# A change to a kernel

A Trainium2 kernel in Tile for eight cores. Each change is traced through the code before it is run; then its result is given, and at the end why.

## The inputs

From the reference program:

~~~python
D_MODEL = 1024
BATCH = 1
SEQ = 256
DEPTH = 2
CHUNK = 64
D_MIX = D_MODEL
N_SUB = 3
EPS = 1e-6
D_FF = ((8 * D_MODEL // 3 + 127) // 128) * 128
M_HEADS = 4
M_DQK = D_MODEL // 16
M_DV = D_MODEL // 8
M_WIDTH = M_HEADS * M_DV
GATE_CAP = 15.0
CONV_WIDTH = D_MODEL // 4
CONV_K = 3
A_HEADS = 4
A_KV_HEADS = 2
A_GROUP = A_HEADS // A_KV_HEADS
A_DH = D_MODEL // 16
A_WIDTH = A_HEADS * A_DH
WINDOW = 128
WIN_CHUNKS = WINDOW // CHUNK
N_BUCKETS = 32
MAX_DISTANCE = 128
SPLIT_SIZES = (M_HEADS * M_DQK, M_HEADS * M_DQK, M_WIDTH, M_HEADS, M_HEADS, M_WIDTH,
               CONV_WIDTH, CONV_WIDTH, CONV_WIDTH,
               A_HEADS * A_DH, A_KV_HEADS * A_DH, A_KV_HEADS * A_DH)
P_IN = sum(SPLIT_SIZES)
kernel_name = 'hybrid_mlstm_conv_swa_block'
_drawn_inputs = setup_float32
def setup_float32(seed: int = 0) -> dict:
    key = jax.random.key(0)
    ks = jax.random.split(key, 18)
    f32 = jnp.float32
    D = D_MODEL
    def nrm(k, shape, scale):
        return jax.random.normal(k, shape, f32) * scale
    return {
        'x': nrm(ks[0], (BATCH, SEQ, D), 1.0),
        'c': nrm(ks[1], (BATCH, D), 1.0),
        'ada_w': nrm(ks[2], (DEPTH, D, N_SUB * 3 * D), 0.5 * D ** -0.5),
        'ada_b': nrm(ks[3], (DEPTH, N_SUB * 3 * D), 0.01),
        'norm_pre': 1.0 + nrm(ks[4], (DEPTH, N_SUB, D), 0.05),
        'norm_post': 1.0 + nrm(ks[5], (DEPTH, N_SUB, D), 0.05),
        'ffn_w_gate': nrm(ks[6], (DEPTH, 2, D, D_FF), D ** -0.5),
        'ffn_w_up': nrm(ks[7], (DEPTH, 2, D, D_FF), D ** -0.5),
        'ffn_w_down': nrm(ks[8], (DEPTH, 2, D_FF, D), D_FF ** -0.5),
        'w_in': nrm(ks[9], (DEPTH, D, P_IN), D ** -0.5),
        'mlstm_igate_bias': nrm(ks[10], (DEPTH, M_HEADS), 0.1),
        'mlstm_fgate_bias': jnp.linspace(3.0, 6.0, M_HEADS, dtype=f32)[None, :]
                            + nrm(ks[11], (DEPTH, M_HEADS), 0.1),
        'mlstm_head_norm': 1.0 + nrm(ks[12], (DEPTH, M_WIDTH), 0.05),
        'conv_w': nrm(ks[13], (DEPTH, CONV_K, CONV_WIDTH), CONV_K ** -0.5),
        'attn_sinks': nrm(ks[14], (DEPTH, A_HEADS), 0.5),
        'rel_bias_table': nrm(ks[15], (N_BUCKETS, A_HEADS), 0.5),
        'w_out': nrm(ks[16], (DEPTH, D_MIX, D), D_MIX ** -0.5),
    }
def setup_float32(seed=0):
    import zlib
    import numpy as np
    out = dict(_drawn_inputs(seed))
    spreads = {}
    factors = {'mlstm_igate_bias': 64.0, 'attn_sinks': 8.0}
    for name, (base, spread) in spreads.items():
        noise = np.random.default_rng([zlib.crc32(name.encode()), seed]).standard_normal(out[name].shape)
        drawn = base * np.exp(spread * noise) if base else spread * noise
        out[name] = jnp.asarray(drawn.astype(out[name].dtype))
    for name, factor in factors.items():
        out[name] = (out[name] * factor).astype(out[name].dtype)
    return out
def setup_inputs():
    return {k: jnp.asarray(v).astype(jnp.bfloat16) for k, v in setup_float32(0).items()}
~~~

## The kernel

This version passes the check below. Parts that the changes do not touch are left out, as marked.

~~~python
import ml_dtypes
import numpy as np
import concourse.bass as bass
from concourse import mybir
BF = mybir.dt.bfloat16
F32 = mybir.dt.float32
I32 = mybir.dt.int32
A = mybir.AluOpType
AF = mybir.ActivationFunctionType
AX = mybir.AxisListType
RG = [list(range(8))]
EPS = 1e-6
NB = 2
T = 128
DFF = 2816
FS = DFF // 8
FBLK = [(0, 128), (128, 128), (256, 96)]
# ... lines 18 to 21 left out
        "ffn_w_gate": (None, None, None, c),
        "ffn_w_up": (None, None, None, c),
        "ffn_w_down": (None, None, c, None),
        "w_out": (None, c, None),
    }
def _bucket(rel):
    n = np.abs(rel)
    large = 8 + (np.log(np.maximum(n, 1) / 8) / np.log(128 / 8) * 8).astype(np.int32)
    large = np.minimum(large, 15)
    return (rel > 0).astype(np.int32) * 16 + np.where(n < 8, n, large)
def _consts():
    ident = np.eye(128, dtype=np.float32)
    s = np.arange(128)
    tri = np.where(s[:, None] > s[None, :], 1e30, 0.0).astype(np.float32)
    i = np.arange(128)[:, None]
    j = np.arange(256)[None, :]
    kc, qc = j // 64 - 2, i // 64
    amask = np.where((kc == qc) | (kc == qc - 1), 0.0, -1e30).astype(np.float32)
    rel = np.arange(384) - 255
    oh = (np.arange(32)[:, None] == _bucket(rel)[None, :]).astype(np.float32)
    return ident, tri, amask, oh
def kernel(tc, ins, outs):
    nc = tc.nc
    V, S, PE, SP, G = nc.vector, nc.scalar, nc.tensor, nc.sync, nc.gpsimd
    out = outs[0]
    pid = nc.partition_id()
    own = bass.ds(pid * 128, 128)
    from contextlib import ExitStack
    with ExitStack() as es:
        cst = es.enter_context(tc.sbuf_pool(name="cst", bufs=1))
# ... lines 52 to 57 stand in the diff
            return bank("A", 3)
        def pb():
            return bank("B", 2)
        def py_():
            return bank("Y", 2)
        c_id, c_tri, c_am, c_oh = _consts()
        kcst = cst.tile([128, 512], BF, name="kcst")
        ident, trim, am = kcst[:, 0:128], kcst[:, 128:256], kcst[:, 256:512]
        ohb = cst.tile([32, 384], BF, name="ohb")
        ones = cst.tile([128, 128], BF, name="ones")
        o1024 = cst.tile([128, 128], BF, name="o1024")
        o128 = cst.tile([128, 128], BF, name="o128")
        onesf = cst.tile([128, 128], F32, name="onesf")
        zerof = cst.tile([128, 128], F32, name="zerof")
        kc = cst.tile([128, 2], F32, name="kc")
        S.preload_act_table_set("natural_log_exp_and_others")
        V.memset(kc[:, 0:1], EPS)
        V.memset(kc[:, 1:2], 15.0)
        def after(i, *deps):
            for d in deps:
                tc.add_manual_dep(
                    i.ins, d.ins.name,
                    mybir.DependencyInfo(mybir.DependencyClass.Sync, mybir.DependencyReason.DATA),
                    reason="order",
                )
        chain = []
        def load(out, in_):
# ... lines 85 to 96 stand in the diff
            src = ins["ada_w"][l].rearrange("(k p) f -> p k f", p=128)
            for hk in range(2):
                k = slice(hk * 4, hk * 4 + 4)
                load(adw[l][:, i, k], src[:, k, bass.ds(pid * 384 + i * 3072, 384)])
        wg, wu, wd = [], [], []
        for s in range(4):
            wg.append(cst.tile([128, 8, FS], BF, name=f"wg{s}"))
            wu.append(cst.tile([128, 8, FS], BF, name=f"wu{s}"))
            wd.append(cst.tile([128, 3, 1024], BF, name=f"wd{s}"))
        def load_ffn(s):
            l, i = divmod(s, 2)
            for hk in range(2):
                for w, n in ((wg, "ffn_w_gate"), (wu, "ffn_w_up")):
                    k = slice(hk * 4, hk * 4 + 4)
                    load(w[s][:, k], ins[n][l, i].rearrange("(k p) f -> p k f", p=128)[:, k])
            load(wd[s][:, 0:2], ins["ffn_w_down"][l, i, 0:256].rearrange("(k p) f -> p k f", p=128))
            load(wd[s][0:96, 2], ins["ffn_w_down"][l, i, 256:352])
        win = [cst.tile([128, 8, 384], BF, name=f"win{l}") for l in range(2)]
        w8 = [cst.tile([128, 8, 8], BF, name=f"w8{l}") for l in range(2)]
        wo = [cst.tile([128, 1024], BF, name=f"wo{l}") for l in range(2)]
        for l in range(2):
            G.memset(win[l][:, :, 192:256], 0.0)
            G.memset(win[l][:, :, 320:384], 0.0)
        def load_win(l):
            src = ins["w_in"][l].rearrange("(k p) f -> p k f", p=128)
            load(w8[l][:], src[:, :, 1024:1032])
            load(wo[l][:], ins["w_out"][l])
            prev = chain[-3:-1]
            def ld(c0, n, off):
                d = SP.dma_start(out=win[l][:, :, c0:c0 + n], in_=src[:, :, bass.ds(off, n)])
                after(d, *prev)
            with tc.If(pid < 4) as c1:
                ld(0, 64, pid * 64)
                ld(64, 64, pid * 64 + 256)
                ld(128, 128, pid * 128 + 1032)
                ld(256, 128, pid * 128 + 512)
            with c1.Else():
                with tc.If(pid < 6) as c2:
                    ld(0, 128, pid * 128 + (1544 - 512))
                    ld(128, 128, pid * 128 + (1800 - 512))
                    ld(256, 128, pid * 128 + (2056 - 512))
                with c2.Else():
# ... lines 139 to 152 stand in the diff
        gs_b = cst.tile([128, 3, 8], BF, name="gs_b")
        gb = cst.tile([128, 2, 2], F32, name="gb")
        sk = cst.tile([128, 2, 2], F32, name="sk")
# ... lines 156 to 175 stand in the diff
        V.memset(onesf[:], 1.0)
        V.memset(zerof[:], 0.0)
        def sigmoid(o, x, scale=-1.0):
            S.activation(o, x, AF.Exp, scale=scale)
            S.activation(o, o, AF.Ln, bias=1.0)
            S.activation(o, o, AF.Exp, scale=-1.0)
        cT = cst.tile([128, 8], BF, name="cT")
        pt = bank("T", 1, BF)
        PE.transpose(pt[:, 0:8], c8[:], ident[0:8, 0:8])
        cf = wk.tile([128, 2, 8], F32, name="cf")
        V.tensor_scalar(cf[:, 0], pt[:, 0:8], -80.0, None, op0=A.max)
# ... lines 187 to 316 stand in the diff
        Gc = [cst.tile([128, 256], F32, name=f"Gc{l}") for l in range(2)]
        Mx = [cst.tile([128, 256], F32, name=f"Mx{l}") for l in range(2)]
        acol = [cst.tile([128, 2], F32, name=f"acol{l}") for l in range(2)]
        uc = [cst.tile([128, 258], F32, name=f"uc{l}") for l in range(2)]
# ... lines 321 to 350 stand in the diff
            for q in range(2):
                for k in range(8):
                    PE.matmul(pg[:, q * 128:q * 128 + 128], lhsT=wrep[l][:, q, k], rhs=hblk(hT, k), start=k == 0, stop=k == 7)
            p12 = pa()
            for q in range(2):
                for k in range(8):
                    PE.matmul(p12[:, q * 128:q * 128 + 128], lhsT=w[:, k, q * 128:q * 128 + 128], rhs=hblk(hT, k), start=k == 0, stop=k == 7)
            p3 = pa()
# ... lines 359 to 532 stand in the diff
~~~

## The check

Each version is built for the chip and then run in the instruction-level simulator with its race detector on. The run must end, and the outputs must be finite and agree with the reference within bounds. A version can fail by a data race, a semaphore race, a deadlock, NaN or inf, wrong values, a read of memory that it has not written, or a refusal by the build. The simulator fills memory that was never written with NaN and refuses most reads of bytes that still belong to an earlier tile. Tile gives a tile its slot at its first write; tiles of one tag take their slots in the order in which the code first writes them, while other ready work may be reordered; a deadlock over slots is found when the kernel is built.

## Change 1, to the kernel above

~~~diff
--- before.py
+++ after.py
@@ -52,6 +52,8 @@
         wk = es.enter_context(tc.sbuf_pool(name="wk", bufs=2))
         psp = es.enter_context(tc.psum_pool(name="psp", bufs=1))
         drp = nc.dram_tensor("bias_scratch", [2, 128, 384], BF)
+        ET = mybir.EngineType
+        es.enter_context(tc.manual_schedule(engines={ET.PE, ET.Activation, ET.DVE, ET.SP}))
         def bank(tag, bufs, dt=F32):
             return psp.tile([128, 512 if dt == F32 else 1024], dt, name="ps_" + tag, tag=tag, bufs=bufs)
         def pa():
@@ -85,12 +87,12 @@
             d = SP.dma_start(out=out, in_=in_)
             chain.append(d)
             if len(chain) > 6:
-                after(d, chain[-4 if len(chain) < 12 else -3])
+                after(d, chain[-4])
         c8 = cst.tile([8, 128], BF, name="c8")
         k_cst = np.concatenate([c_id, c_tri, c_am], axis=1).astype(ml_dtypes.bfloat16)
         xs = cst.tile([32, 1024], BF, name="xs")
         vr0 = cst.tile([96, 128], BF, name="vr0")
-        vr1 = cst.tile([80, 128], BF, name="vr1")
+        vr1 = cst.tile([72, 128], BF, name="vr1")
         vr2 = cst.tile([72, 128], BF, name="vr2")
         adw = [cst.tile([128, 3, 8, 384], BF, name=f"adw{l}") for l in range(2)]
         def load_ada(l, i):
@@ -139,14 +141,12 @@
                     ld(0, 128, pid * 128 + (2312 - 768))
                     ld(128, 64, pid * 64 + (2568 - 384))
                     ld(256, 64, pid * 64 + (2696 - 384))
-        S.dma_start(out=c8[:], in_=ins["c"].rearrange("a (k p) -> (a k) p", p=128))
+        SP.dma_start(out=c8[:], in_=ins["c"].rearrange("a (k p) -> (a k) p", p=128))
         S.dma_start(out=kcst[:], in_=nc.inline_tensor(k_cst, name="k_cst")[:, :])
+        load_ada(0, 0)
         for b in range(NB):
             S.dma_start(out=xs[b * 16:b * 16 + 16], in_=ins["x"][0, bass.ds(pid * 16 + b * 128, 16)])
-        load_ada(0, 0)
         S.dma_start(out=vr1[0:72], in_=ins["ada_b"][0].rearrange("(k p) -> k p", p=128))
-        S.dma_start(out=vr1[72:74], in_=ins["mlstm_head_norm"][:, bass.ds((pid % 4) * 128, 128)])
-        S.dma_start(out=vr1[74:80], in_=ins["conv_w"].rearrange("l k f -> (l k) f")[:, bass.ds((pid % 2) * 128, 128)])
         S.dma_start(out=vr0[0:48], in_=ins["norm_pre"].rearrange("l s (k p) -> (l s k) p", p=128))
         S.dma_start(out=vr0[48:96], in_=ins["norm_post"].rearrange("l s (k p) -> (l s k) p", p=128))
         load_ffn(0)
@@ -156,20 +156,26 @@
         tb_ = cst.tile([32, 4], BF, name="tb_")
         h4 = pid % 4
         g2 = pid % 2
+        SP.dma_start(out=tb_[:], in_=ins["rel_bias_table"][:, :])
+        SP.dma_start(out=ohb[:], in_=nc.inline_tensor(c_oh.astype(ml_dtypes.bfloat16), name="k_oh")[:, :])
         for j, n in enumerate(("mlstm_igate_bias", "mlstm_fgate_bias", "attn_sinks")):
-            load(gs_b[:, j], ins[n].rearrange("l h -> (l h)").unsqueeze(0).to_broadcast([128, 8]))
-        load(tb_[:], ins["rel_bias_table"][:, :])
-        load(ohb[:], nc.inline_tensor(c_oh.astype(ml_dtypes.bfloat16), name="k_oh")[:, :])
+            SP.dma_start(out=gs_b[:, j], in_=ins[n].rearrange("l h -> (l h)").unsqueeze(0).to_broadcast([128, 8]))
+        vr3 = cst.tile([8, 128], BF, name="vr3")
+        SP.dma_start(out=vr3[0:2], in_=ins["mlstm_head_norm"][:, bass.ds((pid % 4) * 128, 128)])
+        SP.dma_start(out=vr3[2:8], in_=ins["conv_w"].rearrange("l k f -> (l k) f")[:, bass.ds((pid % 2) * 128, 128)])
+        load_ada(0, 1)
         load_win(0)
-        load_ada(0, 1)
-        load_ada(0, 2)
-        load_ffn(1)
-        load(vr2[:], ins["ada_b"][1].rearrange("(k p) -> k p", p=128))
-        for i in range(3):
-            load_ada(1, i)
-        load_ffn(2)
-        load_win(1)
-        load_ffn(3)
+        def loads2():
+            load_ada(0, 2)
+            load_ffn(1)
+        def loads3():
+            SP.dma_start(out=vr2[:], in_=ins["ada_b"][1].rearrange("(k p) -> k p", p=128))
+            load_ada(1, 0)
+            load_ffn(2)
+            load_ada(1, 1)
+            load_win(1)
+            load_ada(1, 2)
+            load_ffn(3)
         V.memset(ones[:], 1.0)
         V.memset(o1024[:], 1.0 / 1024)
         V.memset(o128[:], 1.0 / 128)
@@ -187,130 +193,200 @@
         sigmoid(cf[:, 1], cf[:, 0])
         V.tensor_tensor(cT[:], pt[:, 0:8], cf[:, 1], op=A.mult)
         vc0 = cst.tile([128, 96], F32, name="vc0")
-        vc1 = cst.tile([128, 80], F32, name="vc1")
+        vc1 = cst.tile([128, 72], F32, name="vc1")
+        vc3 = cst.tile([128, 8], F32, name="vc3")
         vc2 = cst.tile([128, 72], F32, name="vc2")
         def vtrans(vc, vr, n):
             p = bank("T", 1, BF)
             PE.transpose(p[:, 0:n], vr[0:n], ident[0:n, 0:n])
             V.tensor_copy(vc[:, 0:n], p[:, 0:n])
-        vtrans(vc0, vr0, 96)
-        for q in (48, 64, 72, 88):
-            V.tensor_scalar(vc0[:, q:q + 8], vc0[:, q:q + 8], 0.5, None, op0=A.mult)
-        vtrans(vc1, vr1, 80)
         av = cst.tile([128, 6, 8], F32, name="av")
         bv = cst.tile([128, 6, 8], F32, name="bv")
         cv = cst.tile([128, 6, 8], F32, name="cv")
-        def gather(dst, src):
-            with tc.collective(replica_groups=RG, shared_outs=[dst], sems=1) as cc:
-                (r,) = cc.sems
-                inc = cc.remote_dma_broadcast_einops(dst, src, remote_sem=r, repeat="R p f -> S p R f")
-                cc.wait_inc(r, inc, acquire=[dst])
-        def alltoall(dst, src):
-            with tc.collective(replica_groups=RG, shared_outs=[dst], sems=1) as cc:
-                (r,) = cc.sems
-                inc = cc.remote_dma_broadcast_einops(dst, src, remote_sem=r, rearrange="R p S f -> S p R f")
-                cc.wait_inc(r, inc, acquire=[dst])
-        def mods(subs):
-            n = len(subs)
-            pm = py_()
-            for x, s in enumerate(subs):
-                l, i = divmod(s, 3)
-                for q in range(3):
-                    col = x * 3 + q
-                    for k in range(8):
-                        i_ = PE.matmul(pm[:, col:col + 1], lhsT=adw[l][:, i, k, q * 128:q * 128 + 128], rhs=cT[:, k:k + 1], start=k == 0, stop=k == 7)
-                        if col == 0 and k == 0 and subs[0] > 0:
-                            after(i_, last[0])
-            ms = wk.tile([128, 3 * n], F32, name=f"ms{subs[0]}", bufs=1)
-            V.tensor_copy(ms[:], pm[:, 0:3 * n])
-            mg = cst.tile([128, 8, 3 * n], F32, name=f"mg{subs[0]}")
-            gather(mg[:], ms[:])
-            for x, s in enumerate(subs):
-                l, i = divmod(s, 3)
-                vb = (vc1, vc2)[l]
-                mm = wk.tile([128, 8, 3], F32, name="mm")
-                V.tensor_tensor(mm[:], mg[:, :, x * 3:x * 3 + 3], vb[:, 24 * i:24 * i + 24].rearrange("p (r f) -> p r f", f=3), op=A.add)
-                m = mm[:].rearrange("p r f -> p (r f)")
-                V.tensor_copy(bv[:, s], m[:, 0:8])
-                V.scalar_tensor_tensor(av[:, s], m[:, 8:16], 1.0, vc0[:, 8 * s:8 * s + 8], op0=A.add, op1=A.mult)
-                V.scalar_tensor_tensor(cv[:, s], m[:, 16:24], 1.0, vc0[:, 48 + 8 * s:56 + 8 * s], op0=A.add, op1=A.mult)
+        def exchange(*xs_):
+            outs_ = [x[0] for x in xs_]
+            with tc.collective(replica_groups=RG, shared_outs=outs_, sems=len(xs_)) as cc:
+                incs = []
+                for (dst, src, kind), r in zip(xs_, cc.sems):
+                    pat = {"repeat": "R p f -> S p R f"} if kind == "ag" else {"rearrange": "R p S f -> S p R f"}
+                    incs.append(cc.remote_dma_broadcast_einops(dst, src, remote_sem=r, **pat))
+                for (dst, src, kind), r, inc in zip(xs_, cc.sems, incs):
+                    cc.wait_inc(r, inc, acquire=[dst])
+        msg = {}
+        def mods_mm(s):
+            l, i = divmod(s, 3)
+            pm = bank("T", 1)
+            for q in range(3):
+                for k in range(8):
+                    PE.matmul(pm[:, q:q + 1], lhsT=adw[l][:, i, k, q * 128:q * 128 + 128], rhs=cT[:, k:k + 1], start=k == 0, stop=k == 7)
+            ms = wk.tile([128, 3], F32, name="ms")
+            V.tensor_copy(ms[:], pm[:, 0:3])
+            mg = wk.tile([128, 8, 3], F32, name="mg")
+            msg[s] = mg
+            return (mg[:], ms[:], "ag")
+        def mods_post(s):
+            l, i = divmod(s, 3)
+            vb = (vc1, vc2)[l]
+            mm = wk.tile([128, 8, 3], F32, name="mm")
+            V.tensor_tensor(mm[:], msg[s][:], vb[:, 24 * i:24 * i + 24].rearrange("p (r f) -> p r f", f=3), op=A.add)
+            m = mm[:].rearrange("p r f -> p (r f)")
+            V.scalar_tensor_tensor(av[:, s], m[:, 8:16], 1.0, vc0[:, 8 * s:8 * s + 8], op0=A.add, op1=A.mult)
+            V.tensor_copy(bv[:, s], m[:, 0:8])
+            V.scalar_tensor_tensor(cv[:, s], m[:, 16:24], 1.0, vc0[:, 48 + 8 * s:56 + 8 * s], op0=A.add, op1=A.mult)
         xT = [cst.tile([128, 8, 16], F32, name=f"xT{b}") for b in range(NB)]
         hsh = [None] * NB
         def bk(v):
             return v.unsqueeze(2).to_broadcast([128, 8, 16])
         def tk(v):
             return v.unsqueeze(1).to_broadcast([128, 8, 16])
-        def rms(src, nm):
+        def sqr(src, nm):
             sq = wk.tile([128, 8, 16], BF, name="sq" + nm)
             S.activation(sq[:], src, AF.Square)
-            p = py_()
+            return sq
+        def stats(sq):
+            p = bank("Y", 2)
             for k in range(8):
                 PE.matmul(p[:, 0:16], lhsT=o1024[:], rhs=sq[:, k], start=k == 0, stop=k == 7)
+            return p
+        def rsq(p, nm):
             r = wk.tile([128, 16], F32, name="rs" + nm)
             S.activation(r[:], p[:, 0:16], AF.Ln, bias=kc[:, 0:1])
             S.activation(r[:], r[:], AF.Exp, scale=-0.5)
             return r
-        def make_h(b, s):
-            xa = wk.tile([128, 8, 16], F32, name="xa")
-            r = rms(xT[b][:], "b")
-            V.tensor_tensor(xa[:], xT[b][:], bk(av[:, s]), op=A.mult)
-            u = wk.tile([128, 8, 16], F32, name="hu")
+        def t816(nm, dt=F32):
+            return wk.tile([128, 8, 16], dt, name=nm)
+        def new_h(b):
+            hsh[b] = wk.tile([128, 8, 16], BF, name=f"hsh{b}")
+        def apply_h(b, s, xa, r):
+            u = t816("hu")
             V.tensor_tensor(u[:], xa[:], tk(r[:]), op=A.mult)
-            hsh[b] = wk.tile([128, 8, 16], BF, name=f"hsh{b}")
             V.tensor_tensor(hsh[b][:], u[:], bk(bv[:, s]), op=A.add)
         ysrc = [None] * NB
-        def P2(b, s):
-            yr = wk.tile([128, 8, 128], BF, name=f"yr{b}", tag=f"rx{b}")
-            alltoall(yr[:], ysrc[b][:])
-            py = py_()
+        def P2(b, s, yr):
+            py = bank("Y", 2)
             for r in range(8):
                 PE.matmul(py[:, 0:128], lhsT=ident, rhs=yr[:, r], start=r == 0, stop=r == 7)
             pyv = py[:, 0:128].rearrange("p (k t) -> p k t", k=8)
-            r1 = rms(pyv, "a")
-            cy = wk.tile([128, 8, 16], F32, name="cy")
+            yield
+            sq = sqr(pyv, "a")
+            cy = t816("cy")
             V.tensor_tensor(cy[:], pyv, bk(cv[:, s]), op=A.mult)
-            tt = wk.tile([128, 8, 16], F32, name="tt")
+            yield
+            p = stats(sq)
+            yield
+            r1 = rsq(p, "a")
+            yield
+            tt = t816("tt")
             V.tensor_tensor(tt[:], cy[:], tk(r1[:]), op=A.mult)
+            yield
             V.tensor_tensor(xT[b][:], xT[b][:], tt[:], op=A.add)
-            if s < 5:
-                make_h(b, s + 1)
-        last = [None]
-        def down(b, blocks, w):
+            yield
+            if s == 5:
+                return
+            sq = sqr(xT[b][:], "b")
+            xa = t816("xa")
+            V.tensor_tensor(xa[:], xT[b][:], bk(av[:, s + 1]), op=A.mult)
+            yield
+            p = stats(sq)
+            yield
+            r = rsq(p, "b")
+            yield
+            apply_h(b, s + 1, xa, r)
+        def drain(z):
+            for _ in z:
+                pass
+        def step(z, n=1):
+            for _ in range(n):
+                next(z, None)
+        def down(b, wt, rhs):
             ys = wk.tile([128, 8, 8, 16], BF, name=f"ys{b}", bufs=1)
             ps = [pb(), pb()]
-            nk = len(blocks)
-            for k, (wt, rhs) in enumerate(blocks):
-                for hb in range(2):
-                    for jj in range(4):
-                        fb = hb * 4 + jj
-                        PE.matmul(ps[hb][:, jj * 128:jj * 128 + 128], lhsT=wt(fb), rhs=rhs, start=k == 0 and jj == 0, stop=k == nk - 1, skip_group_check=True)
             for hb in range(2):
-                dst = ys[:, :, hb * 4:hb * 4 + 4, :].rearrange("p s j i -> p j s i")
-                src = ps[hb][:].rearrange("p (j s i) -> p j s i", j=4, s=8)
-                if hb == 0:
-                    S.copy(dst, src)
-                else:
-                    last[0] = V.tensor_copy(dst, src)
+                for jj in range(4):
+                    fb = hb * 4 + jj
+                    PE.matmul(ps[hb][:, jj * 128:jj * 128 + 128], lhsT=wt(fb), rhs=rhs, start=True, stop=True)
+                evac(ys, ps, hb)
             ysrc[b] = ys[:].rearrange("p s j i -> p s (j i)")
         def hblk(hT, k):
             return hT[:, :, k * 16:k * 16 + 16]
-        def ffn1(b, s, f):
-            hT = wk.tile([128, 8, 128], BF, name=f"hT{b}", tag=f"rx{b}")
-            gather(hT[:], hsh[b][:].rearrange("p k t -> p (k t)"))
+        def ffn1(b, s, f, hT, z):
             act = wk.tile([128, 3, 128], BF, name="act")
-            for j, (o, n) in enumerate(FBLK):
-                p = pa()
-                for q, w in enumerate((wg[f], wu[f])):
-                    for k in range(8):
-                        PE.matmul(p[0:n, q * 128:q * 128 + 128], lhsT=w[:, k, o:o + n], rhs=hblk(hT, k), start=k == 0, stop=k == 7)
-                gc = wk.tile([128, 128], F32, name="gc")
-                V.tensor_scalar(gc[0:n], p[0:n, 0:128], -80.0, None, op0=A.max)
-                sg = wk.tile([128, 128], F32, name="sg")
-                sigmoid(sg[0:n], gc[0:n])
-                gu = wk.tile([128, 128], F32, name="gu")
-                V.tensor_tensor(gu[0:n], gc[0:n], p[0:n, 128:256], op=A.mult)
-                V.tensor_tensor(act[0:n, j], gu[0:n], sg[0:n], op=A.mult)
-            down(b, [((lambda fb, k=k, n=n: wd[f][0:n, k, fb * 128:fb * 128 + 128]), act[0:n, k]) for k, (o, n) in enumerate(FBLK)], None)
+            pg, pu = pa(), pa()
+            def mm(p, w, j):
+                o, n = FBLK[j]
+                for k in range(8):
+                    PE.matmul(p[0:n, j * 128:j * 128 + 128], lhsT=w[:, k, o:o + n], rhs=hblk(hT, k), start=k == 0, stop=k == 7)
+            gc = wk.tile([128, 384], F32, name="gc")
+            sg = wk.tile([128, 384], F32, name="sg")
+            c01, c2 = (slice(0, 128), slice(0, 256)), (slice(0, 96), slice(256, 384))
+            def clamp(c):
+                V.tensor_scalar(gc[c], pg[c], -80.0, None, op0=A.max)
+            def silu(c):
+                V.tensor_tensor(gc[c], gc[c], sg[c], op=A.mult)
+            def sig(c, i):
+                if i == 0:
+                    S.activation(sg[c], gc[c], AF.Exp, scale=-1.0)
+                elif i == 1:
+                    S.activation(sg[c], sg[c], AF.Ln, bias=1.0)
+                else:
+                    S.activation(sg[c], sg[c], AF.Exp, scale=-1.0)
+            actf = act[:].rearrange("p j t -> p (j t)")
+            def prod(c):
+                V.tensor_tensor(actf[c], gc[c], pu[c], op=A.mult)
+            for j in range(3):
+                mm(pg, wg[f], j)
+                if j == 1:
+                    clamp(c01)
+                    sig(c01, 0)
+            clamp(c2)
+            sig(c2, 0)
+            sig(c01, 1)
+            step(z)
+            mm(pu, wu[f], 0)
+            step(z)
+            sig(c01, 2)
+            silu(c01)
+            sig(c2, 1)
+            step(z)
+            step(z)
+            mm(pu, wu[f], 1)
+            sig(c2, 2)
+            step(z)
+            prod(c01)
+            mm(pu, wu[f], 2)
+            step(z)
+            silu(c2)
+            prod(c2)
+            step(z)
+            def w(k):
+                n = FBLK[k][1]
+                return (lambda fb: wd[f][0:n, k, fb * 128:fb * 128 + 128]), act[0:n, k]
+            ys = wk.tile([128, 8, 8, 16], BF, name=f"ys{b}", bufs=1)
+            ps = [pb(), pb()]
+            def dn(hb, k):
+                wt, rhs = w(k)
+                for jj in range(4):
+                    fb = hb * 4 + jj
+                    PE.matmul(ps[hb][:, jj * 128:jj * 128 + 128], lhsT=wt(fb), rhs=rhs, start=k == 0 and jj == 0, stop=k == 2, skip_group_check=True)
+            dn(0, 0)
+            dn(0, 1)
+            dn(1, 0)
+            step(z)
+            step(z)
+            dn(0, 2)
+            evac(ys, ps, 0)
+            dn(1, 1)
+            dn(1, 2)
+            evac(ys, ps, 1)
+            ysrc[b] = ys[:].rearrange("p s j i -> p s (j i)")
+            drain(z)
+        def evac(ys, ps, hb):
+            dst = ys[:, :, hb * 4:hb * 4 + 4, :].rearrange("p s j i -> p j s i")
+            src = ps[hb][:].rearrange("p (j s i) -> p j s i", j=4, s=8)
+            if hb == 0:
+                V.tensor_copy(dst, src)
+            else:
+                S.copy(dst, src)
         wrep = [cst.tile([128, 2, 8, 128], BF, name=f"wrep{l}") for l in range(2)]
         kT = [cst.tile([64, 256], BF, name=f"kT{l}") for l in range(2)]
         vv = [cst.tile([128, 2, 128], BF, name=f"vv{l}") for l in range(2)]
@@ -321,30 +397,35 @@
         akT = [cst.tile([128, 256], BF, name=f"akT{l}") for l in range(2)]
         vz = [cst.tile([128, 2, 192], BF, name=f"vz{l}") for l in range(2)]
         bias = cst.tile([128, 2, 256], F32, name="bias")
+        for l in range(2):
+            G.memset(uc[l][:, 0:2], 0.0)
+            G.memset(vz[l][:], 0.0)
+        bbs = []
+        def bias_out():
+            tb2 = cst.tile([32, 2], BF, name="tb2")
+            V.tensor_copy(tb2[:], tb_[:, bass.ds(g2 * 2, 2)])
+            for h in range(2):
+                p = bank("T", 1)
+                PE.matmul(p[:, 0:384], lhsT=tb2[:, h:h + 1].to_broadcast([32, 128]), rhs=ohb[:], start=True, stop=True)
+                rb = wk.tile([128, 384], BF, name="rb")
+                V.tensor_copy(rb[:], p[:, 0:384])
+                SP.dma_start(out=drp[h], in_=rb[:])
+        def bias_back():
+            for h in range(2):
+                bb = wk.tile([128, 256], BF, name="bb")
+                SP.dma_start(out=bb[:], in_=bass.AP(drp, h * 128 * 384 + 127, [[383, 128], [1, 256]]))
+                bbs.append(bb)
         def mixer_setup():
             for l in range(2):
                 V.tensor_copy(gb[:, l, 0:1], gs_b[:, 0, bass.ds(h4 + 4 * l, 1)])
                 V.tensor_copy(gb[:, l, 1:2], gs_b[:, 1, bass.ds(h4 + 4 * l, 1)])
                 V.tensor_copy(sk[:, l], gs_b[:, 2, bass.ds(g2 * 2 + 4 * l, 2)])
-            tb2 = cst.tile([32, 2], BF, name="tb2")
-            V.tensor_copy(tb2[:], tb_[:, bass.ds(g2 * 2, 2)])
-            for l in range(2):
-                G.memset(uc[l][:, 0:2], 0.0)
-                G.memset(vz[l][:], 0.0)
-            for h in range(2):
-                p = pa()
-                PE.matmul(p[:, 0:384], lhsT=tb2[:, h:h + 1].to_broadcast([32, 128]), rhs=ohb[:], start=True, stop=True)
-                rb = wk.tile([128, 384], BF, name="rb")
-                V.tensor_copy(rb[:], p[:, 0:384])
-                S.dma_start(out=drp[h], in_=rb[:])
-                bb = wk.tile([128, 256], BF, name="bb")
-                src = bass.AP(drp, h * 128 * 384 + 127, [[383, 128], [1, 256]])
-                S.dma_start(out=bb[:], in_=src)
-                V.tensor_tensor(bias[:, h], bb[:], am, op=A.add)
+            vtrans(vc3, vr3, 8)
+            for h in range(2):
+                V.tensor_tensor(bias[:, h], bbs[h][:], am, op=A.add)
         def make_wrep(l):
             for q in range(2):
-                i = V.tensor_copy(wrep[l][:, q], w8[l][:, :, bass.ds(h4 + 4 * q, 1)].to_broadcast([128, 8, 128]))
-                after(i, last[0])
+                V.tensor_copy(wrep[l][:, q], w8[l][:, :, bass.ds(h4 + 4 * q, 1)].to_broadcast([128, 8, 128]))
         def proj(b, l, hT):
             w = win[l]
             pg = pa()
@@ -359,174 +440,252 @@
             for k in range(8):
                 PE.matmul(p3[:, 0:128], lhsT=w[:, k, 256:384], rhs=hblk(hT, k), start=k == 0, stop=k == 7)
             return pg, p12, p3
-        def mlstm(b, l, pg, p12, p3, mx):
+        def mlstm(b, l, pg, p12, p3, mx, z):
             tb = slice(b * 128, b * 128 + 128)
             th = wk.tile([128, 2, 128], F32, name="th")
-            for q in range(2):
+            for q in (1, 0):
                 V.tensor_scalar(th[:, q], pg[:, q * 128:q * 128 + 128], gb[:, l, q:q + 1], -600.0, op0=A.add, op1=A.max)
-            sigmoid(th[:], th[:], scale=-2.0 / 15)
+            S.activation(th[:], th[:], AF.Exp, scale=-2.0 / 15)
+            qT = wk.tile([64, 128], BF, name="qT")
+            V.tensor_copy(qT[:], p12[0:64, 0:128])
+            S.activation(th[:], th[:], AF.Ln, bias=1.0)
+            V.tensor_copy(kT[l][:, tb], p12[64:128, 0:128])
+            S.activation(th[:], th[:], AF.Exp, scale=-1.0)
+            step(z)
+            pc = pb()
+            for j in range(b + 1):
+                PE.matmul(pc[:, j * 128:j * 128 + 128], lhsT=kT[l][:, j * 128:j * 128 + 128], rhs=qT[:], start=True, stop=True)
             sp = wk.tile([128, 128], F32, name="spl")
             S.activation(sp[:], th[:, 1], AF.Exp, scale=-30.0, bias=kc[:, 1:2])
+            vf = wk.tile([128, 128], BF, name="vf")
+            V.tensor_copy(vf[:], p3[:, 0:128])
             S.activation(sp[:], sp[:], AF.Ln, bias=1.0)
-            V.tensor_scalar(th[:, 0], th[:, 0], 30.0, -15.0, op0=A.mult, op1=A.add)
+            step(z)
+            vt = bank("T", 1, BF)
+            PE.transpose(vt[:, 0:128], vf[:], ident)
             gi = 0.0 if b == 0 else Gc[l][:, 127:128]
             V.tensor_tensor_scan(Gc[l][:, tb], onesf[:], sp[:], gi, op0=A.mult, op1=A.add)
             ab = wk.tile([128, 128], F32, name="ab")
-            V.tensor_tensor(ab[:], th[:, 0], Gc[l][:, tb], op=A.add)
+            V.scalar_tensor_tensor(ab[:], th[:, 0], 30.0, Gc[l][:, tb], op0=A.mult, op1=A.add)
+            step(z)
             mi = -1e30 if b == 0 else Mx[l][:, 127:128]
             V.tensor_tensor_scan(Mx[l][:, tb], zerof[:], ab[:], mi, op0=A.add, op1=A.max)
+            step(z)
+            mt = wk.tile([128, 128], F32, name="mt")
+            V.tensor_tensor(mt[:], Mx[l][:, tb], trim, op=A.add)
             jk = wk.tile([128, 128], F32, name="jk")
             V.scalar_tensor_tensor(jk[:], ab[:], 1.0, ident, op0=A.mult, op1=A.mult, accum_out=acol[l][:, b:b + 1])
-            mt = wk.tile([128, 128], F32, name="mt")
-            V.tensor_tensor(mt[:], Mx[l][:, tb], trim, op=A.add)
             D = wk.tile([128, 2, 128], F32, name="D")
             if b == 1:
                 S.activation(D[:, 0], Mx[l][:, tb], AF.Exp, scale=-1.0, bias=acol[l][:, 0:1])
             S.activation(D[:, b], mt[:], AF.Exp, scale=-1.0, bias=acol[l][:, b:b + 1])
+            V.tensor_copy(vv[l][:, b], vt[:, 0:128])
+            step(z)
             fl = wk.tile([128, 128], F32, name="fl")
             V.tensor_tensor(fl[:], Gc[l][:, tb], Mx[l][:, tb], op=A.subtract)
-            S.activation(fl[:], fl[:], AF.Exp)
-            qT = wk.tile([64, 128], BF, name="qT")
-            V.tensor_copy(qT[:], p12[0:64, 0:128])
-            V.tensor_copy(kT[l][:, tb], p12[64:128, 0:128])
-            vf = wk.tile([128, 128], BF, name="vf")
-            V.tensor_copy(vf[:], p3[:, 0:128])
-            vt = bank("T", 1, BF)
-            PE.transpose(vt[:, 0:128], vf[:], ident)
-            V.tensor_copy(vv[l][:, b], vt[:, 0:128])
-            gs = wk.tile([128, 128], F32, name="gs")
-            V.tensor_scalar(gs[:], p12[:, 128:256], -80.0, None, op0=A.max)
-            sigmoid(gs[:], gs[:])
-            V.tensor_scalar(gs[:], gs[:], vc1[:, 72 + l:73 + l], None, op0=A.mult)
             P = wk.tile([128, 2, 128], BF, name="P")
-            pc = pb()
             for j in range(b + 1):
-                PE.matmul(pc[:, j * 128:j * 128 + 128], lhsT=kT[l][:, j * 128:j * 128 + 128], rhs=qT[:], start=True, stop=True)
                 V.scalar_tensor_tensor(P[:, j], pc[:, j * 128:j * 128 + 128], 0.125, D[:, j], op0=A.mult, op1=A.mult)
             pq = pb()
             pn, pd, pm = pq[:, 0:128], pq[:, 128:256], pq[:, 256:384]
             for j in range(b + 1):
-                PE.matmul(pn[:, 0:128], lhsT=vv[l][:, j], rhs=P[:, j], start=j == 0, stop=j == b)
+                PE.matmul(pn, lhsT=vv[l][:, j], rhs=P[:, j], start=j == 0, stop=j == b)
             for j in range(b + 1):
-                PE.matmul(pd[:, 0:128], lhsT=ones[:], rhs=P[:, j], start=j == 0, stop=j == b)
+                PE.matmul(pd, lhsT=ones[:], rhs=P[:, j], start=j == 0, stop=j == b)
+            S.activation(fl[:], fl[:], AF.Exp, bias=kc[:, 1:2])
+            step(z)
             sn = wk.tile([128, 128], BF, name="sn")
-            S.activation(sn[:], pn[:, 0:128], AF.Square)
-            PE.matmul(pm[:, 0:128], lhsT=o128[:], rhs=sn[:], start=True, stop=True)
+            S.activation(sn[:], pn, AF.Square)
+            step(z)
+            PE.matmul(pm, lhsT=o128[:], rhs=sn[:], start=True, stop=True)
+            gs = wk.tile([128, 128], F32, name="gs")
+            V.tensor_scalar(gs[:], p12[:, 128:256], -80.0, None, op0=A.max)
             da = wk.tile([128, 128], F32, name="da")
-            S.activation(da[:], pd[:, 0:128], AF.Abs)
+            S.activation(da[:], pd, AF.Abs)
             V.tensor_tensor(da[:], da[:], fl[:], op=A.max)
             V.scalar_tensor_tensor(da[:], da[:], EPS, da[:], op0=A.mult, op1=A.mult)
-            V.tensor_tensor(da[:], da[:], pm[:, 0:128], op=A.add)
+            V.tensor_tensor(da[:], da[:], pm, op=A.add)
+            step(z)
+            S.activation(gs[:], gs[:], AF.Exp, scale=-1.0)
             S.activation(da[:], da[:], AF.Ln)
+            S.activation(gs[:], gs[:], AF.Ln, bias=1.0)
             S.activation(da[:], da[:], AF.Exp, scale=-0.5)
-            V.tensor_tensor(gs[:], pn[:, 0:128], gs[:], op=A.mult)
+            S.activation(gs[:], gs[:], AF.Exp, scale=-1.0)
+            step(z)
+            V.scalar_tensor_tensor(da[:], da[:], vc3[:, l:l + 1], pn, op0=A.mult, op1=A.mult)
             V.tensor_tensor(mx[:], da[:], gs[:], op=A.mult)
-        def conv(b, l, pg, p12, p3, mx):
+        def conv(b, l, pg, p12, p3, mx, z):
             o = 2 + b * 128
+            step(z, 2)
             x_ = wk.tile([128, 128], F32, name="xsc")
             S.copy(x_[:], p3[:, 0:128])
             u = uc[l]
             V.tensor_tensor(u[:, o:o + 128], p12[:, 128:256], x_[:], op=A.mult)
-            cw = 74 + 3 * l
+            step(z, 2)
+            cw = 2 + 3 * l
             y = wk.tile([128, 128], F32, name="yc")
-            V.tensor_scalar(y[:], u[:, o:o + 128], vc1[:, cw + 2:cw + 3], None, op0=A.mult)
-            V.scalar_tensor_tensor(y[:], u[:, o - 1:o + 127], vc1[:, cw + 1:cw + 2], y[:], op0=A.mult, op1=A.add)
-            V.scalar_tensor_tensor(y[:], u[:, o - 2:o + 126], vc1[:, cw:cw + 1], y[:], op0=A.mult, op1=A.add)
+            V.tensor_scalar(y[:], u[:, o:o + 128], vc3[:, cw + 2:cw + 3], None, op0=A.mult)
+            V.scalar_tensor_tensor(y[:], u[:, o - 1:o + 127], vc3[:, cw + 1:cw + 2], y[:], op0=A.mult, op1=A.add)
+            step(z, 1)
+            V.scalar_tensor_tensor(y[:], u[:, o - 2:o + 126], vc3[:, cw:cw + 1], y[:], op0=A.mult, op1=A.add)
             V.tensor_tensor(mx[:], p12[:, 0:128], y[:], op=A.mult)
-        def attn(b, l, pg, p12, p3, mx):
+        def attn(b, l, pg, p12, p3, mx, z):
             tb = slice(b * 128, b * 128 + 128)
             qz = wk.tile([128, 2, 128], BF, name="qz")
             V.memset(qz[:], 0.0)
+            S.copy(akT[l][0:64, tb], p12[0:64, 128:256])
+            S.copy(akT[l][64:128, tb], p12[0:64, 128:256])
             V.tensor_copy(qz[0:64, 0], p12[0:64, 0:128])
             V.tensor_copy(qz[64:128, 1], p12[64:128, 0:128])
-            S.copy(akT[l][0:64, tb], p12[0:64, 128:256])
-            S.copy(akT[l][64:128, tb], p12[0:64, 128:256])
+            step(z)
             vf = wk.tile([128, 128], BF, name="vf")
-            V.tensor_copy(vf[:], p3[:, 0:128])
+            S.copy(vf[:], p3[:, 0:128])
+            nk = 128 * (b + 1)
+            j0 = 256 - nk
+            po, pcs = pb(), pb()
+            pp = wk.tile([128, 2, 256], BF, name="pp")
+            ss = wk.tile([128, 2, 256], F32, name="ss")
+            m = wk.tile([128, 2, 2], F32, name="m")
+            rr = wk.tile([128, 2, 4], F32, name="rr")
+            for h in range(2):
+                PE.matmul(pcs[:, h * 256:h * 256 + nk], lhsT=qz[:, h], rhs=akT[l][:, 0:nk], start=True, stop=True)
             vt = bank("T", 1, BF)
             PE.transpose(vt[:, 0:128], vf[:], ident)
+            step(z)
+            for h in range(2):
+                V.scalar_tensor_tensor(ss[:, h, 0:nk], pcs[:, h * 256:h * 256 + nk], 0.125, bias[:, h, j0:256], op0=A.mult, op1=A.add)
             S.copy(vz[l][:, b, 64:128], vt[:, 0:64])
-            nk = 128 * (b + 1)
-            j0 = 256 - nk
-            po = pb()
-            pcs = pb()
-            first = True
-            for h in range(2):
-                pc = pcs[:, h * 256:h * 256 + 256]
-                PE.matmul(pc[:, 0:nk], lhsT=qz[:, h], rhs=akT[l][:, 0:nk], start=True, stop=True)
-                ss = wk.tile([128, 256], F32, name="ss")
-                V.scalar_tensor_tensor(ss[:, 0:nk], pc[:, 0:nk], 0.125, bias[:, h, j0:256], op0=A.mult, op1=A.add)
-                m = wk.tile([128, 4], F32, name="m")
-                V.tensor_reduce(m[:, 0:1], ss[:, 0:nk], axis=AX.X, op=A.max)
-                V.tensor_scalar(m[:, 1:2], m[:, 0:1], sk[:, l, h:h + 1], -1.0, op0=A.max, op1=A.mult)
-                rr = wk.tile([128, 4], F32, name="rr")
-                S.activation(ss[:, 0:nk], ss[:, 0:nk], AF.Exp, bias=m[:, 1:2], accum_out=rr[:, 0:1])
-                S.activation(rr[:, 1:2], sk[:, l, h:h + 1], AF.Exp, bias=m[:, 1:2])
-                V.tensor_tensor(rr[:, 2:3], rr[:, 0:1], rr[:, 1:2], op=A.add)
-                V.reciprocal(rr[:, 3:4], rr[:, 2:3])
-                pp = wk.tile([128, 256], BF, name="pp")
-                V.tensor_scalar(pp[:, 0:nk], ss[:, 0:nk], rr[:, 3:4], None, op0=A.mult)
-                pt = bank("T", 1, BF)
+            step(z, 2)
+            for h in range(2):
+                V.tensor_reduce(m[:, h, 0:1], ss[:, h, 0:nk], axis=AX.X, op=A.max)
+                V.tensor_scalar(m[:, h, 1:2], m[:, h, 0:1], sk[:, l, h:h + 1], -1.0, op0=A.max, op1=A.mult)
+                S.activation(ss[:, h, 0:nk], ss[:, h, 0:nk], AF.Exp, bias=m[:, h, 1:2], accum_out=rr[:, h, 0:1])
+                S.activation(rr[:, h, 1:2], sk[:, l, h:h + 1], AF.Exp, bias=m[:, h, 1:2])
+                if h == 0:
+                    step(z)
+            step(z)
+            for h in range(2):
+                V.tensor_tensor(rr[:, h, 2:3], rr[:, h, 0:1], rr[:, h, 1:2], op=A.add)
+                V.reciprocal(rr[:, h, 3:4], rr[:, h, 2:3])
+                V.tensor_scalar(pp[:, h, 0:nk], ss[:, h, 0:nk], rr[:, h, 3:4], None, op0=A.mult)
+            step(z)
+            pt = bank("T", 1, BF)
+            for h in range(2):
                 for j in range(b + 1):
-                    PE.transpose(pt[:, j * 128:j * 128 + 128], pp[:, j * 128:j * 128 + 128], ident)
-                pT = wk.tile([128, 256], BF, name="pT")
-                V.tensor_copy(pT[:, 0:nk], pt[:, 0:nk])
+                    PE.transpose(pt[:, h * 256 + j * 128:h * 256 + j * 128 + 128], pp[:, h, j * 128:j * 128 + 128], ident)
+            pT = wk.tile([128, 2, 256], BF, name="pT")
+            V.tensor_copy(pT[:, :, 0:nk], pt[:, 0:512].rearrange("p (h k) -> p h k", h=2)[:, :, 0:nk])
+            step(z)
+            for h in range(2):
                 for j in range(b + 1):
                     c0 = 64 if h == 0 else 0
-                    PE.matmul(po[:, 0:128], lhsT=vz[l][:, j, c0:c0 + 128], rhs=pT[:, j * 128:j * 128 + 128], start=first, stop=h == 1 and j == b)
-                    first = False
+                    PE.matmul(po[:, 0:128], lhsT=vz[l][:, j, c0:c0 + 128], rhs=pT[:, h, j * 128:j * 128 + 128], start=h == 0 and j == 0, stop=h == 1 and j == b)
             V.tensor_copy(mx[:], po[:, 0:128])
-        def mix1(b, s, l):
-            hT = wk.tile([128, 8, 128], BF, name=f"hT{b}", tag=f"rx{b}")
-            gather(hT[:], hsh[b][:].rearrange("p k t -> p (k t)"))
+        def mix1(b, s, l, hT, mkz):
             ps = proj(b, l, hT)
             mx = wk.tile([128, 128], BF, name=f"mx{b}")
             with tc.If(pid < 4) as c1:
-                mlstm(b, l, *ps, mx)
+                z = mkz()
+                mlstm(b, l, *ps, mx, z)
+                drain(z)
             with c1.Else():
                 with tc.If(pid < 6) as c2:
-                    conv(b, l, *ps, mx)
+                    z = mkz()
+                    conv(b, l, *ps, mx, z)
+                    drain(z)
                 with c2.Else():
-                    attn(b, l, *ps, mx)
-            down(b, [((lambda fb: wo[l][:, fb * 128:fb * 128 + 128]), mx[:])], None)
-        mods([0])
+                    z = mkz()
+                    attn(b, l, *ps, mx, z)
+                    drain(z)
+            down(b, lambda fb: wo[l][:, fb * 128:fb * 128 + 128], mx[:])
+        m0 = mods_mm(0)
+        exchange(m0)
         px = bank("T", 1, BF)
         for k in range(8):
             PE.transpose(px[:, k * 32:k * 32 + 32], xs[:, k * 128:k * 128 + 128], ident[0:32, 0:32])
         for b in range(NB):
             V.tensor_copy(xT[b][:], px[:, 0:256].rearrange("p (k b t) -> p k b t", k=8, b=2)[:, :, b])
-            make_h(b, 0)
-        def P1(b, s):
+        vtrans(vc1, vr1, 72)
+        vtrans(vc0, vr0, 96)
+        for q in (48, 64, 72, 88):
+            V.tensor_scalar(vc0[:, q:q + 8], vc0[:, q:q + 8], 0.5, None, op0=A.mult)
+        sqs = [sqr(xT[b][:], "b") for b in range(NB)]
+        sts = [stats(q) for q in sqs]
+        rss = [rsq(p, "b") for p in sts]
+        mods_post(0)
+        hT = [None, None]
+        def new_hT(b):
+            hT[b] = wk.tile([128, 8, 128], BF, name=f"hT{b}", tag=f"rx{b}")
+            return (hT[b][:], hsh[b][:].rearrange("p k t -> p (k t)"), "ag")
+        for b in range(NB):
+            new_h(b)
+            xa = t816("xa")
+            V.tensor_tensor(xa[:], xT[b][:], bk(av[:, 0]), op=A.mult)
+            apply_h(b, 0, xa, rss[b])
+        exchange(new_hT(0), new_hT(1))
+        extra = None
+        for n in range(12):
+            s, b = divmod(n, 2)
             l, i = divmod(s, 3)
+            p = n - 1
+            ex = []
+            if n >= 2:
+                ex.append(new_hT(b))
+            if n >= 1:
+                ps_, pb_ = divmod(p, 2)
+                yr = wk.tile([128, 8, 128], BF, name=f"yr{pb_}", tag=f"rx{pb_}")
+                ex.append((yr[:], ysrc[pb_], "a2a"))
+                if extra is not None:
+                    ex.append(extra)
+                exchange(*ex)
+                if extra is not None:
+                    mods_post(ps_ + 1)
+                if ps_ < 5:
+                    new_h(pb_)
+            extra = None
+            def mkz():
+                return P2(pb_, ps_, yr) if n >= 1 else iter(())
             if i == 1:
-                mix1(b, s, l)
+                mix1(b, s, l, hT[b], mkz)
             else:
-                ffn1(b, s, 2 * l + i // 2)
-        P1(0, 0)
-        for s in range(6):
-            if s > 0:
-                P2(1, s - 1)
-            P1(1, s)
-            if s == 0:
-                mods([1, 2])
+                z = mkz()
+                ffn1(b, s, 2 * l + i // 2, hT[b], z)
+                drain(z)
+            if b == 0 and s < 5:
+                if s == 2:
+                    vtrans(vc2, vr2, 72)
+                extra = mods_mm(s + 1)
+            if n == 0:
+                bias_out()
+                loads2()
+            if n == 1:
+                bias_back()
+                loads3()
                 mixer_setup()
                 make_wrep(0)
-            if s == 2:
+            if n == 5:
                 make_wrep(1)
-                vtrans(vc2, vr2, 72)
-                mods([3, 4, 5])
-            P2(0, s)
-            if s < 5:
-                P1(0, s + 1)
-        P2(1, 5)
-        for b in range(NB):
-            xb = wk.tile([128, 8, 16], BF, name="xb")
+        def out_src(b):
+            xb = t816("xb", BF)
             V.tensor_copy(xb[:], xT[b][:])
-            pt = bank("T", 1, BF)
+            xg = wk.tile([128, 8, 128], BF, name=f"xg{b}", tag=f"rx{b}")
+            return xg, (xg[:], xb[:].rearrange("p k t -> p (k t)"), "ag")
+        def out_dst(b, xg):
+            ob = cst.tile([128, 1024], BF, name=f"ob{b}")
+            pt = bank("A", 3, BF)
             for k in range(8):
-                PE.transpose(pt[0:16, k * 128:k * 128 + 128], xb[:, k], ident)
-            xt = wk.tile([16, 1024], BF, name="xt")
-            V.tensor_copy(xt[:], pt[0:16, 0:1024])
-            og = adw[b][0:16].rearrange("p a k f -> p (a k f)")[:, 0:8192].rearrange("p (r f) -> p r f", r=8)
-            gather(og, xt[:])
-            SP.dma_start(out=out[0, b * 128:b * 128 + 128].rearrange("(r i) f -> i r f", i=16), in_=og)
+                PE.transpose(pt[:, k * 128:k * 128 + 128], hblk(xg, k), ident)
+            V.tensor_copy(ob[:, 0:512], pt[:, 0:512])
+            S.copy(ob[:, 512:1024], pt[:, 512:1024])
+            SP.dma_start(out=out[0, b * 128:b * 128 + 128], in_=ob[:])
+        yr = wk.tile([128, 8, 128], BF, name="yr1", tag="rx1")
+        xg0, ex0 = out_src(0)
+        exchange((yr[:], ysrc[1], "a2a"), ex0)
+        z = P2(1, 5, yr)
+        step(z, 2)
+        step(z, 2)
+        out_dst(0, xg0)
+        drain(z)
+        xg1, ex1 = out_src(1)
+        exchange(ex1)
+        out_dst(1, xg1)
~~~

### Trace

1. Hunks in order.
 - `manual_schedule` fixes program order on PE, Activation, DVE and SP. Pool stays free.
 - `load` always chains on `chain[-4]`, and `vr1` shrinks to 72 rows.
 - `c8` moves to SP. The head norm and conv rows move to the new `vr3` [8,128]. Small loads go to SP, and late weights go into `loads2`/`loads3`.
 - `vc3` is added. `gather`/`alltoall` become `exchange`. `mods` splits into `mods_mm` (tag T) and `mods_post`.
 - `P2` becomes a generator. `ffn1` gets 384-wide `gc`/`sg`, and `evac` is new.
 - Bias setup is split into `bias_out`, `bias_back` and `mixer_setup`, with its bank moving from A to T.
 - The mixers take `z`. `mlstm` drops the -15, and `attn` merges its heads.
 - The driver runs n = 0..11. The output goes through `xg` (tag rx) and `ob`.

2. Are moved loads written before use? `load_ada(0,0)`, `load_ffn(0)`, `load_ada(0,1)` and `load_win(0)` precede the loop. `mods_mm(1)` runs at n=0 on `adw[0][:,1]`, already loaded. `mods_mm(2)` runs at n=2, and its `load_ada(0, 2)` was issued at n=0. At n=4, `vtrans(vc2, vr2, 72)` and `mods_mm(3)` read data from `loads3`, issued at n=1. FFN slot 1 is first used at n=4 and was loaded at n=0; slot 2 at n=6 and slot 3 at n=10 come from n=1. `make_wrep(1)` at n=5 reads `w8[1]`, also from n=1. Every writer precedes its reader.

3. Does in-order SP stall on something that needs a later load? In `bias_out`, `SP.dma_start(out=drp[h], in_=rb[:])` waits for DVE work after `ffn1` of n=0. That work needs `wg[0]`, `wd[0]`, `tb_` and `ohb`, all queued earlier. In `bias_back` SP waits for its own DRAM writes. No dependence points forward.

4. Scratch DRAM: two DMAs on one queue are not ordered by that queue; the Trainium skill asks for a completion wait between a write and a dependent read. Both touch the tensor `drp` through Tile, which tracks read-after-write and emits the waits. The last index per head is 127 + 383·127 + 255 = 49023, below 49152. `bb` has two slots for two live tiles.

5. The rx tags, two slots each. rx0 receives hT0, yr0 (n=1), hT0 (n=2), yr0 (n=3), and so on. The third tile needs the first hT0, last read by `ffn1` at n=0. The fourth needs yr0 of n=1, consumed by `P2` in that trip. rx1 receives hT1, yr1 (n=2), hT1 (n=3). At the end xg0 follows yr0 of n=11, and xg1 follows the final yr1, whose `drain(z)` precedes `exchange(ex1)`. No slot waits for a later reader.

6. Does `hsh` have a value when sent? At n=1 `new_h(0)` comes after the exchange, `P2(0,0,yr)` fills it inside `ffn1`, and n=2 sends it. At n=2 `new_h(1)` is filled by `P2(1,0)` in all three branches of `mix1`, each ending in `drain(z)`. At n=11 ps_ = 5, so `P2` returns before needing it. `mkz` runs in the same trip, so its captured `yr`, `pb_` and `ps_` are current.

7. Modulations: `extra` made at even n is exchanged at n+1, where ps_ = s. `mods_post(ps_ + 1)` then precedes `av[:, s + 1]` in `P2(0, s)`. `msg[s]` keeps the tile, and two `mg` slots suffice. Columns keep the r·3+q layout.

8. PSUM tags total A3+B2+Y2+T1 = 8 banks. Y: `py`, the stats `p`, then a second `p` that needs `py` free; `sqr` and the `cy` product are emitted before it. T with one slot: in `attn`, `vt` is read by `S.copy(vz[l]...)` before `pt`; in `mlstm`, `vt` is read by `V.tensor_copy(vv[l][:, b], vt[:, 0:128])` before the next T tile. B: `attn` writes `pcs` before `po`, and `down` takes both slots after `mx` is written. Program order satisfies each release.

9. Could overlapping engine accesses collide in a bank? DVE's `clamp(c01)` reads `pg` before PE writes j=2 there, and PE writes `pm` beside ACT's read of `pd`. Tile serializes two engines on one bank of a tensor.

10. Accumulation bits in `ffn1`: `dn(hb, 0)` sets start only at jj=0. That clears the bank's bits, so jj=1..3 overwrite and set theirs; k=1 and 2 add. `dn(1,0)` falling between `dn(0,1)` and `dn(0,2)` uses another bank. In `down` each start group is finished when the next clears bits.

11. FFN shapes: c01 covers 128×256 and c2 covers 96×128. `mm` writes j=2 on `p[0:96, 256:384]`, and `w(2)` reads `act[0:96, 2]`. The rows 96–127 of that block are never read. For each slice the order is clamp, Exp, Ln, Exp, `silu`, `prod`; `pu` columns 0–255 exist before `prod(c01)`.

12. Is `mlstm` still right without -15? `ab` now equals the old value plus 15, so `Mx` and `acol` both rise by 15 and cancel in D. `fl` would fall by exp(-15), and `bias=kc[:, 1:2]`, set to 15.0, restores it. The head norm moved to `vc3[:, l:l + 1]`, which matches rows 0–1 of `vr3`. Conv columns 2+3l match rows 2–7. The last products give pn·rsqrt·norm·gate, as before.

13. `attn` with b=0: nk=128, j0=128. `pT` copies only the first 128 of each 256-column half, exactly what the transposes wrote. With b=1 all 512 bf16 columns (1 KiB) are filled. Each DVE instruction here has at most one PSUM tensor.

14. Output: xg[p, r, k·16+i] transposed through `hblk(xg, k)` gives token r·16+i and feature k·128+p, the order in which `xs` was loaded. The source of that transpose is a three-dimensional view, 128 elements per partition with dim 0 as partitions; matmul already takes the same view as moving operand. Whether the builder takes it in a transpose is not printed. `ob` adds 4 KiB per partition, small growth.

15. Removed names: `last`, `mods`, `make_h`, `rms`, `gather` and `P1` have no remaining use in the printed lines. The `after` edge on `last[0]` in `make_wrep` only ordered work on DVE that fixed program order now orders.

16. No fault was found. The riskiest new access is `hsh`, filled from three branches and sent next trip; `drain(z)` in each branch closes it. The 3-D transpose source is the remaining doubt. The forecast is that the version passes.

Verdict before the run: it passes the check (chance of passing: 77 in 100).

### Result

The version was refused by the build.

~~~text
AssertionError: matmul: the stationary operand (lhsT) lowers to [[1024, 128], [128, 8], [1, 16]], which must be a [K, M] pattern with exactly one free dimension (got 3 dims including the partition dim); slice or rearrange lhsT so its free dims merge (the compiler back end: "RHS AP can only have one free dimension")
~~~

## Trying a fix

Step 14 only doubted this line. The message says that a stationary operand lowers to [[1024, 128], [128, 8], [1, 16]]: 128 partitions, then two free dimensions. `PE.transpose` in `out_dst` makes its source stationary, and the change passes `hblk(xg, k)`: 8 senders 128 elements apart, 16 tokens each. They cannot merge, since 16·1 is not 128. As `rhs` the view is moving, so the projections pass. The other printed transposes and `lhsT` slices have one free dimension.

This repair gives the 128 tokens one constant step. Storing `xb` as token by k places element k of token r·16+i at r·128+i·8+k = 8·(r·16+i)+k, one step of 8, with no further copy.

`ob` also adds 4096 bytes; counted over the printed tiles, the total is about 214 thousand, above about 212,800. It moves into `adw[b]`, idle by then.

~~~diff
--- before.py
+++ after.py
@@ -667,16 +667,17 @@
                 make_wrep(1)
         def out_src(b):
-            xb = t816("xb", BF)
-            V.tensor_copy(xb[:], xT[b][:])
+            xb = wk.tile([128, 16, 8], BF, name="xb")
+            V.tensor_copy(xb[:].rearrange("p t k -> p k t"), xT[b][:])
             xg = wk.tile([128, 8, 128], BF, name=f"xg{b}", tag=f"rx{b}")
-            return xg, (xg[:], xb[:].rearrange("p k t -> p (k t)"), "ag")
+            return xg, (xg[:], xb[:].rearrange("p t k -> p (t k)"), "ag")
         def out_dst(b, xg):
-            ob = cst.tile([128, 1024], BF, name=f"ob{b}")
+            ob = adw[b][:, 0].rearrange("p k f -> p (k f)")[:, 0:1024]
+            xv = xg[:].rearrange("p r f -> p (r f)").rearrange("p (t k) -> p t k", k=8)
             pt = bank("A", 3, BF)
             for k in range(8):
-                PE.transpose(pt[:, k * 128:k * 128 + 128], hblk(xg, k), ident)
+                PE.transpose(pt[:, k * 128:k * 128 + 128], xv[:, :, k], ident)
             V.tensor_copy(ob[:, 0:512], pt[:, 0:512])
             S.copy(ob[:, 512:1024], pt[:, 512:1024])
-            SP.dma_start(out=out[0, b * 128:b * 128 + 128], in_=ob[:])
+            SP.dma_start(out=out[0, b * 128:b * 128 + 128], in_=ob)
         yr = wk.tile([128, 8, 128], BF, name="yr1", tag="rx1")
         xg0, ex0 = out_src(0)
~~~

The source becomes [[1024, 128], [8, 128]] with an offset of k, one free dimension, and sender and receiver agree on the layout. `adw[b]` has 3072 elements in its first block, enough for 1024, and its last matmul precedes the output. The build stopped while tracing the tail, so slot deadlocks, the SBUF total of about 210 thousand bytes, and races are still untested. Those hidden faults are the main risk. Chance of passing: 69 in 100.

The patched version passed the check.

The pass confirms that the build takes the step-8 source and that the regrouped layout gives right outputs; the patched version was not run on a chip. It cures the fault for the check and keeps the change's output path. It gives up only the separate `ob` tiles: the copies now wait for earlier uses of `adw[b]`. No run tested that hunk alone, so the count above about 212,800 bytes and the need for the move are not proven.

## Why change 1 failed

The rule comes from the message: here the stationary operand must be a [K, M] pattern whose free dimensions merge into exactly one. A transpose puts its data in that slot, and a constant step other than 1 is still one free dimension. Before the change, the output path transposed `xb[:, k]`, whose 16 elements are contiguous, and `hblk` stood only as `rhs=`, the moving operand.

On a chip. The build refuses this version, so no program exists and nothing reaches a chip.

The trace in hindsight. Step 14 met the failing line and named its three-dimensional view. It then leaned on "matmul already takes the same view as moving operand" and left the rest as not printed. What went unchecked was which operand slot the data of a transpose takes. The printed code gave a strong hint: each kept transpose, such as `PE.transpose(px[:, k * 32:k * 32 + 32], xs[:, k * 128:k * 128 + 128], ident[0:32, 0:32])`, has a source with one free dimension. The Trainium skill's page on TensorE gives the transpose as `out = in.T @ identity`; set against its matmul, `lhsT.T @ rhs`, that puts `in` in the stationary place.

Step 14 also called the 4 KiB of `ob` small growth without a total; by the count over the printed tiles that growth is what takes the sum past about 212,800 bytes, though no build reported it.

Step 16 ranked `hsh` as the riskiest access and kept this operand only as a remaining doubt. The failing build stopped here, so it tested none of the later risks. The patched version then passed with the schedule, the exchanges and the mixers of the change left as they were, which bears out the verdicts of steps 2 to 13 for this check, though not each reason given.

To carry over. When a change feeds a matmul's `lhsT` (outside `perf_mode=DoubleRow`, which takes a 3D AP) or the data of a TensorE transpose from a view, treat that view as the stationary operand and check that its free dimensions merge into one; that the same view is accepted as a matmul's `rhs` shows nothing about this slot.
